# Adaptive-norm transformer blocks: four feed-forward layers and two attention layers

A Trainium2 kernel in Tile, and a series of changes to it. Each change is traced through the code, then its result is given.

The kernel runs the blocks ffn 0, even, ffn 1, ffn 2, odd and ffn 3 on 256 rows of width 1024. `pump` loads weights by DMA into the eight tiles of `slots` in job order. `prep` splits each piece into a high and a low F32R tile, on the scalar engine and on vector or gpsimd, and `mm3` multiplies them into PSUM, whose tags "acc" and "w" have four banks each. The modulation vectors are built in the background: `bg` advances `tick`, lets `due` run any finA or finB whose tick has come, then takes parts from `bgq` whose jobs lie below `lim` and `nxt[0]`. Tile orders readers and writers by data dependence, and a tile gets its slot at its first write.

## The inputs

The reference program's inputs, by name, type and shape:

~~~text
x: float32 [1, 256, 1024]
c: float32 [1, 1024]
t5_bias: float32 [32, 16]
ada_w: float32 [2, 1024, 9216]
ada_b: float32 [2, 9216]
norm_g: float32 [2, 3, 1024]
ffn_w_in: float32 [2, 2, 1024, 5504]
ffn_w_out: float32 [2, 2, 2752, 1024]
ev_w_in: float32 [1, 1024, 1720]
ev_w_out: float32 [1, 1024, 1024]
mla_q_norm_g: float32 [1, 256]
mla_kv_norm_g: float32 [1, 128]
mla_w_uq: float32 [1, 256, 768]
mla_w_ukv: float32 [1, 128, 1024]
mla_qk_g: float32 [1, 2, 96]
nsa_cmp_pe: float32 [1, 2, 32, 64]
nsa_cmp_w1: float32 [1, 2, 2048, 256]
nsa_cmp_w2: float32 [1, 2, 256, 64]
nsa_qk_g: float32 [1, 2, 64]
od_w_in: float32 [1, 1024, 3072]
od_w_out: float32 [1, 512, 1024]
dil_qk_g: float32 [1, 2, 64]
moba_qk_g: float32 [1, 2, 64]
~~~

## The kernel

This version passes the check below. Parts that the changes do not touch are left out, as marked.

~~~python
import math
from contextlib import ExitStack
import numpy as np
import concourse.bass as bass
import concourse.tile as tile
from concourse import mybir
from concourse._compat import with_exitstack
F32 = mybir.dt.float32
I32 = mybir.dt.int32
F32R = mybir.dt.float32r
AF = mybir.ActivationFunctionType
OP = mybir.AluOpType
AX = mybir.AxisListType
S = 256
D = 1024
DFF = 2752
EPS = 1e-6
NEG = -1e30
NS = 8
XN = 4
SLOT = 2048
HLN = 4
CP_ID, CP_MASK, CP_MC, CP_ROPE, CP_ONE, CP_FOLD, CP_SEL, CP_HM, CP_NEG, CP_W = 0, 128, 384, 416, 544, 576, 640, 768, 776, 806
NROW = 43
NCOPY = 32
R_N, R_D, R_M = 37, 39, 41
# ... lines 27 to 36 left out
):
    nc = tc.nc
    V, A, G, T = nc.vector, nc.scalar, nc.gpsimd, nc.tensor
    def AP(src, off, dims):
        return bass.AP(tensor=src.tensor, offset=src.offset + off, ap=[list(d) for d in dims])
    const = ctx.enter_context(tc.tile_pool(name="const", bufs=1))
    slots = ctx.enter_context(tc.tile_pool(name="slots", bufs=NS))
    hl = ctx.enter_context(tc.tile_pool(name="hl", bufs=HLN))
    keep = ctx.enter_context(tc.tile_pool(name="keep", bufs=1))
    small = ctx.enter_context(tc.tile_pool(name="small", bufs=4))
    psum = ctx.enter_context(tc.tile_pool(name="psum", bufs=4, space=bass.MemoryType.PSUM))
    dram = ctx.enter_context(tc.tile_pool(name="dram", bufs=1, space=bass.MemoryType.DRAM))
    ctx.enter_context(tc.manual_schedule())
    def acc():
        return psum.tile([128, 512], F32, tag="acc", name="acc")
    def wps():
        return psum.tile([128, 512], F32, tag="w", name="wps")
# ... lines 54 to 57 left out
    def add_job(name, parts):
        index[name] = len(jobs)
        jobs.append((name, parts))
        done_flags.append(False)
    live = []
    def pump():
        while nxt[0] < len(jobs):
# ... lines 65 to 74 left out
            t = slots.tile([128, SLOT], F32, name="slot")
# ... lines 76 to 80 left out
    def take(name):
        assert name in tiles, name
        front[0] = max(front[0], index[name])
        return tiles[name]
    def done(name):
        done_flags[index[name]] = True
        tiles.pop(name)
        pump()
# ... lines 89 to 93 left out
    def add_piece(name, src, dst, rows, cols, last):
        pieces.append((name, src, dst, rows, cols, last, phase[0]))
    def open_extra(pool, n, ph, w=1024):
        extra.update(pool=pool, n=n, phase=ph, w=w)
    def close_extra():
        assert not extra["live"]
        extra.update(n=0, phase=())
    owed = []
    split = [V]
    def settle():
        while owed:
            owed.pop(0)()
    def prep(later=False):
        if npre[0] >= len(pieces):
            return False
        name, src, dst, rows, cols, last, ph = pieces[npre[0]]
        if name not in tiles:
            return False
        if extra["live"] < extra["n"] and ph in extra["phase"]:
            pool = extra["pool"]
            extra["live"] += 1
        elif len(ready) - extra["live"] < HLN:
            pool = hl
        else:
            return False
        npre[0] += 1
        w = src(take(name))
        width = 1024 if pool is hl else extra["w"]
        h = pool.tile([128, width], F32R, tag="H", name="H")
        l = pool.tile([128, width], F32R, tag="L", name="L")
        hv, lv = dst(h[0:rows, 0:cols]), dst(l[0:rows, 0:cols])
        A.activation(hv, w, AF.Copy)
        eng = split[0]
        def rest():
            eng.tensor_tensor(lv, w, hv.bitcast(F32), op=OP.subtract)
            if last:
                done(name)
        ready.append((h, l, pool))
        if later:
            owed.append(rest)
        else:
            rest()
        return True
    def piece(i):
        settle()
        while len(ready) <= i:
            if not prep():
                bg_next()
        return ready[i][0:2]
    def pop(n=1, ahead=True):
        for _ in range(n):
            if ready.pop(0)[2] is not hl:
                extra["live"] -= 1
        while ahead and prep():
            pass
    def mm3(o, sh, sl, wh, wl, start, stop):
        T.matmul(o, lhsT=sh, rhs=wh, start=start, stop=False)
        T.matmul(o, lhsT=sh, rhs=wl, start=False, stop=False)
        T.matmul(o, lhsT=sl, rhs=wh, start=False, stop=stop)
    def ada_job(i, s, jhs=(0, 1)):
        for jh in jhs:
            add_job(("ada", i, s, jh), [(
                lambda t: t[:, 0:2048].rearrange("p (j c) -> p j c", j=4),
                AP(ada_w, i * D * 9 * D + jh * 4 * 9 * D + s * 512, [[8 * 9 * D, 128], [9 * D, 4], [1, 512]]))])
    WI = 2 * DFF
# ... lines 159 to 182 left out
    def u_piece(f, u, kp):
# ... lines 184 to 188 left out
        add_piece(("ab", f, c, kh),
                  lambda t: t[:, 0:2 * nk * width].rearrange("p (s k c) -> p k s c", s=2, k=nk)
                  [:, kk:kk + 2, :, 256 * h:256 * h + n],
                  lambda v: v.rearrange("p (k s c) -> p k s c", k=2, s=2), 128, 4 * n,
                  (h == 1 or u == 10) and kk + 2 == nk)
    def o_piece(f, u, ft):
        rows = 64 if (u, ft) == (10, 1) else 128
        add_piece(("o", f, u), lambda t: t[0:rows, 1024 * ft:1024 * ft + 1024], ident_dst, rows, 1024, ft == 1)
    def ffn_stream(f, ada, first=None):
        ada = list(ada)
        n = len(ada)
        share = [0, 1, 3, 5, 7, 8, 8] if first else [n * c // 5 for c in range(6)] + [n]
        phase[0] = f
        for c in range(6):
            for kh in range(4 if c < 5 else 2):
                if c == 0 and kh == 2 and first:
                    first()
                ab_job(f, c, kh)
            if c:
                o_job(f, 2 * c - 1)
            o_job(f, 2 * c)
            if f == 0 and c == 2:
                add_job("bias", lambda: write_bias())
            for a in ada[share[c]:share[c + 1]]:
                ada_job(*a)
        for u in range(11):
            if u == 0 and first:
                for uu in range(2):
                    for kp in range(2):
                        u_piece(f, uu, kp)
                for uu in range(2):
                    for kp in range(2, 4):
                        u_piece(f, uu, kp)
            elif not (u == 1 and first):
                for kp in range(4):
                    u_piece(f, u, kp)
            if 0 < u < 9:
                for ft in range(2):
                    o_piece(f, u - 1, ft)
        for u in range(8, 11):
            for ft in range(2):
                o_piece(f, u, ft)
    def norm_ada(n):
        i, b = divmod(n, 3)
        return [(i, 6 * b + s) for s in (0, 2, 1, 3)]
    def gate_ada(n):
        i, b = divmod(n, 3)
        return [(i, 6 * b + s) for s in (4, 5)]
    add_job("x", lambda: [nc.sync.dma_start(xs[t], AP(x_in, t * 128 * D, [[D, 128], [1, D]])) for t in range(2)])
    for a in norm_ada(0)[0:2]:
        ada_job(*a)
    plan_ada = {"f0": gate_ada(0) + norm_ada(1) + norm_ada(2)[0:2], "ev": gate_ada(1) + norm_ada(2)[2:4],
                "f1": gate_ada(2) + norm_ada(3) + norm_ada(4)[0:2], "f2": norm_ada(4)[2:4] + gate_ada(3) + norm_ada(5),
                "od": gate_ada(4), "f3": gate_ada(5)}
    ffn_stream(0, plan_ada["f0"], first=lambda: [ada_job(*a) for a in norm_ada(0)[2:4]])
    EVA = ((0, 2), (1, 0), (1, 2))
    EVC = (((0, 0, 416), (416, 928, 384)), ((0, 416, 512), (512, 1312, 408)))
    ev_ada = [(*a, (jh,)) for a in plan_ada["ev"] for jh in range(2)]
    for h in range(2):
        m = (800, 920)[h]
        phase[0] = ("ev", -1)[h]
        for kh in range(4):
            add_job(("evi", h, kh), [(
                lambda t, m=m, d=d, n=n: t[:, 0:2 * m].rearrange("p (k c) -> p k c", k=2)[:, :, d:d + n],
                AP(ev_w_in, kh * 256 * 1720 + c, [[1720, 128], [128 * 1720, 2], [1, n]])) for d, c, n in EVC[h]])
            for k in range(2):
                add_piece(("evi", h, kh), lambda t, k=k, m=m: t[:, m * k:m * k + m], ident_dst, 128, m, k == 1)
            if (h, kh) in EVA:
                ada_job(*ev_ada.pop(0))
    add_job(("uq",), [
# ... lines 259 to 268 left out
    for j in range(4):
# ... lines 270 to 274 left out
        for k in range(2):
            add_piece(("evo", j), lambda t, k=k: t[:, 1024 * k:1024 * k + 1024], ident_dst, 128, 1024, k == 1)
    ffn_stream(1, plan_ada["f1"])
    ffn_stream(2, plan_ada["f2"])
    od_ada = list(plan_ada["od"])
    for q in range(6):
        phase[0] = "od" if q < 2 else -1
        for kh in range(2):
            add_job(("odi", q, kh), [(
                lambda t: t[:, 0:2048].rearrange("p (k c) -> p k c", k=4),
                AP(od_w_in, kh * 512 * 3072 + (0, 1, 2, 4, 5, 3)[q] * 512, [[3072, 128], [128 * 3072, 4], [1, 512]]))])
            if q in (1, 3) and kh == 0:
                ada_job(*od_ada.pop(0))
            for k in range(2):
# ... lines 289 to 291 left out
    for j in range(2):
# ... lines 293 to 295 left out
        for k in range(2):
            add_piece(("odo", j), lambda t, k=k: t[:, 1024 * k:1024 * k + 1024], ident_dst, 128, 1024, k == 1)
    ffn_stream(3, plan_ada["f3"])
    xs = [keep.tile([128, D], F32, name=f"x{t}") for t in range(2)]
    cact = const.tile([128, 8], F32, name="cact")
    craw = const.tile([128, 8], F32, name="craw")
    cp = const.tile([128, CP_W], F32, name="cp")
    es0 = ExitStack()
    fp0 = es0.enter_context(tc.tile_pool(name="ffn0", bufs=2))
    setup_cm = tc.tile_pool(name="setup", bufs=1)
    setup = setup_cm.__enter__()
    rows = [setup.tile([n, 128], F32, name=f"rows{r}") for r, n in enumerate((72, 72, 48, NROW))]
# ... lines 308 to 315 left out
    ropeg = const.tile([128, 2, 32], F32, name="ropeg")
    vec = [const.tile([128, n], F32, name=f"vec{r}") for r, n in enumerate((72, 72, 48, NROW))]
    ones = const.tile([128, 1], F32, name="ones")
    onesr = const.tile([128, 128], F32R, name="onesr")
    V.memset(ones, 1.0)
    bias_c = const.tile([128, 2, 8, 15], F32, name="bias_c")
    scr = dram.tile([24, NCOPY, 384], F32, name="scr")
    t5x = setup.tile([33, 16], F32, name="t5x")
    t5r = setup.tile([128, 16], F32, name="t5r")
    t5d = setup.tile([128, 4, 8], F32, name="t5d")
    rb = setup.tile([16, 4, 384], F32, name="rb")
    oh = setup.tile([33, 1536], F32, name="oh")
    ohw = setup.tile([128, 496], F32, name="ohw")
# ... lines 329 to 347 left out
    def vcol(r):
        return vec[3][:, r:r + 1]
# ... lines 350 to 359 left out
    def rsqrt(r, v, n):
        t = small.tile([128, 40], F32, tag="rs", name="rs", bufs=2)[0:r.shape[0], 0:n]
# ... lines 362 to 369 left out
    def half_mean(v, m):
        V.tensor_scalar(v, v, 0.5 / m, 0.5 * EPS, op0=OP.mult, op1=OP.add)
    modS, modG, gates = {}, {}, {}
    def ada_steps(i, s, factor, eng):
        b, q = divmod(s, 6)
        n = 3 * i + b
        st = []
        first = n == 0 and q in (0, 2)
        def begin():
            st.append(small.tile([128, 512], F32, tag="ada", name="ada", bufs=3))
            if q >= 4:
                G.memset(st[0], 0.0)
                G.dma_start(st[0][0:1, :], AP(ada_b, i * 9 * D + s * 512, [[512, 1], [1, 512]]))
        def part(jh, js):
            if not st:
                begin()
            w = take(("ada", i, s, jh))[:, 0:2048].rearrange("p (j c) -> p j c", j=4)
            c4 = cact[:, 4 * jh:4 * jh + 4]
            a = st[0]
            if eng is V:
                for j in js:
                    if first and j == 3:
                        if jh == 0:
                            st.append(acc())
                        for c in range(4):
                            T.matmul(st[1][:, c:c + 1], lhsT=w[:, 3, 128 * c:128 * c + 128], rhs=c4[:, 3:4],
                                     start=jh == 0 and c == 0, stop=False, skip_group_check=True)
                    elif jh == 0 and j == 0 and q < 4:
                        V.tensor_scalar(a, w[:, j], c4[:, j:j + 1], None, op0=OP.mult)
                    else:
                        V.scalar_tensor_tensor(a, w[:, j], c4[:, j:j + 1], a, op0=OP.mult, op1=OP.add)
            else:
                G.tensor_tensor(w, w, c4[:, :, None].to_broadcast([128, 4, 512]), op=OP.mult)
                G.tensor_tensor(w[:, 0:2], w[:, 0:2], w[:, 2:4], op=OP.add)
                if jh == 0 and q < 4:
                    G.tensor_tensor(a, w[:, 0], w[:, 1], op=OP.add)
                else:
                    G.tensor_tensor(w[:, 0], w[:, 0], w[:, 1], op=OP.add)
                    G.tensor_tensor(a, a, w[:, 0], op=OP.add)
            if js[-1] == 3:
                done(("ada", i, s, jh))
        def finA():
            if q >= 4:
                st.extend(keep.tile([128, 512], F32R, tag="ytmp", name="ahl", bufs=2) for _ in range(2))
                A.activation(st[1], st[0], AF.Copy)
                owed.append(lambda: V.tensor_tensor(st[2], st[0], st[1].bitcast(F32), op=OP.subtract))
        def finB():
            settle()
            ps = st[1] if first else (acc if n == 0 and q < 4 else wps)()
            if q >= 4:
                if q == 4:
                    gates[n] = keep.tile([128, D], F32, tag="gate", name="gate", bufs=1)
                for z in range(2):
                    T.matmul(ps, lhsT=onesr, rhs=st[1 + z], start=z == 0, stop=z == 1)
                A.activation(gates[n][:, (q - 4) * 512:(q - 3) * 512], ps, AF.Copy, scale=factor)
                return
            for c in range(4):
                T.matmul(ps[:, c:c + 1], lhsT=st[0][:, 128 * c:128 * c + 128], rhs=ones,
                         start=c == 0 and not first, stop=c == 3, skip_group_check=True)
            bcol = vec[i][:, 4 * s:4 * s + 4]
            c0 = 4 * (q % 2)
            if q < 2:
                if n not in modS:
                    modS[n] = const.tile([128, 8], F32, name=f"modS{n}")
                V.tensor_tensor(modS[n][:, c0:c0 + 4], ps[:, 0:4], bcol, op=OP.add)
            else:
                if n not in modG:
                    modG[n] = const.tile([128, 8], F32, name=f"modG{n}")
                o = modG[n][:, c0:c0 + 4]
                V.scalar_tensor_tensor(o, ps[:, 0:4], 1.0, bcol, op0=OP.add, op1=OP.add)
                V.tensor_tensor(o, o, vec[2][:, 8 * n + c0:8 * n + c0 + 4], op=OP.mult)
        cut = ((0, 1), (2, 3)) if eng is V else ((0, 1, 2, 3),)
        return begin, [(("ada", i, s, jh), lambda jh=jh, js=js: part(jh, js)) for jh in range(2) for js in cut], finA, finB
    bgq, fins, tick = [], [], [0]
    TRE, TRF, TRO = 3, 4, 4
    SPL = (1, 0, 0)
    LB = nc.sync, nc.sync, nc.sync
    OF = (7, 8, 9, 10)
    TTJ = 5
    PRE = 1
    OG, FG, RG = 3, 4, 1
    C0, NT = 1, 3
    AHE, AHF, AHO = 1, 1, 1
    FB, FBG = 5, 5
    PA = 1, 1, 1, 1, 1, 1, 1, 1, 1, 1, 1, 1, 1, 1, 1, 1, 1, 1, 1, 0
    PB = 1, 1, 1, 1, 1, 1, 1, 1
    PO = 1, 1, 1, 1, 1, 1, 1, 1, 1, 1, 1, 0
    POB = 2
    def bg_fill(lst, eng=V):
        steps = [(3 * i + s // 6, ada_steps(i, s, 1.0 if (3 * i + s // 6) % 3 == 1 else 0.5, eng)) for i, s in lst]
        for z, (_, (_, parts, fa, fb)) in enumerate(steps):
            nb_ = steps[z + 1][1][0] if z + 1 < len(steps) and lst[z + 1][1] % 6 >= 4 else None
            def last(p=parts[-1][1], fa=fa, fb=fb, nb_=nb_, fbt=FBG if lst[z][1] % 6 >= 4 else FB):
                p()
                if nb_:
                    nb_()
                fins.append((tick[0] + 2, fa))
                fins.append((tick[0] + fbt, fb))
            for nm, p in parts[:-1]:
                bgq.append((index[nm], p))
            bgq.append((index[parts[-1][0]], last))
        if steps and lst[0][1] % 6 >= 4:
            steps[0][1][0]()
    def due(force=False):
        while fins and (force or fins[0][0] <= tick[0]):
            fins.pop(0)[1]()
    def bg(n=2):
        tick[0] += 1
        due()
        lim = index[pieces[npre[0]][0]] if npre[0] < len(pieces) else len(jobs)
        while bgq and n > 0 and bgq[0][0] < min(lim, nxt[0]):
            n -= 1
            bgq.pop(0)[1]()
    def bg_next():
        if len(fins) > 1:
            due(True)
        bgq.pop(0)[1]()
    def bg_flush():
        while bgq:
            bg_next()
        due(True)
    def xtile():
        return keep.tile([128, 1152], F32, tag="xn", name="xn", bufs=3)
    def norm_scale(t, v):
        r = small.tile([128, 1], F32, tag="nr", name="nr")
# ... lines 495 to 497 left out
        return xn
    def norm_turn(two, bank):
        pss = []
        for t, q, xn in two:
            pss.append(bank())
            for k in range(4):
                T.transpose(pss[-1][:, 128 * k:128 * k + 128], xn[:, (4 * q + k) * 128:(4 * q + k + 1) * 128], ident)
        return pss
    def norm_T(n, two, y, pss):
        yH, yL = y
        yts = []
        for z, ((t, q, _), ps) in enumerate(zip(two, pss)):
            yt = keep.tile([128, 4, 128], F32, tag="ytmp", name="ytmp", bufs=2)
# ... lines 511 to 523 left out
    def new_y():
        return tuple(keep.tile([128, 2, 8, 128], F32R, tag=f"y{z}", name=f"y{z}", bufs=1) for z in range(2))
    def ybuf(z, dtype=F32):
        return keep.tile([128, 2048], dtype, tag=f"y{z}", name=f"yb{z}", bufs=1)
    def residual(t, o, gate, last, ahead=0):
        ss = small.tile([128, 2], F32, tag="ss", name="ss")
        v = small.tile([128, 2], F32, tag="nv", name="nv")
        for h in range(2):
            sl = slice(512 * h, 512 * h + 512)
            tmp = keep.tile([128, 512], F32, tag="ytmp", name="rtmp", bufs=2)
# ... lines 534 to 547 left out
    class Block:
        def __init__(self, o, n):
            self.o, self.n, self.last = o, n, n == 5
            self.y = None
            self.xn = [None, None]
        def res(self, t, ahead=0):
            if t:
                split[0] = G if RG else V
                for _ in range(PRE):
                    prep()
                split[0] = V
            v = residual(t, self.o, gates[self.n], self.last, ahead)
            if not self.last:
                self.xn[t] = norm_scale(t, v)
        def tr(self, t, bank=wps):
            if self.last:
                return
            if self.y is None:
                self.y = new_y()
            two = [(t, q, self.xn[t]) for q in range(2)]
            norm_T(self.n + 1, two, self.y, norm_turn(two, bank))
    cnt = [0]
    def evac(dst, src):
# ... lines 571 to 581 left out
    def split_evac(dst, src):
        A.activation(dst[0], src, AF.Copy)
        V.tensor_tensor(dst[1], src, dst[0].bitcast(F32), op=OP.subtract)
    es12 = None
    def ffn(f, blk, ada, begin=None):
        n = (0, 2, 3, 5)[f]
        if not begin:
            bg_fill(ada)
        with (es0 if f == 0 else ExitStack()) as es:
            def more():
                if f != 2:
                    open_extra((es12 if f == 1 else es).enter_context(tc.tile_pool(name=f"hl{f}", bufs=XN)),
                               XN, (1, 2) if f == 1 else (f,))
            if not begin:
                more()
            fp = fp0 if f == 0 else es.enter_context(tc.tile_pool(name=f"ffn{f}", bufs=2))
            st = {}
            o = None
            def mmU(ab, t, kp, m, h, l):
                yH, yL = blk.y
                for kk in range(2):
                    k = 2 * kp + kk
# ... lines 604 to 606 left out
            def silu(u, ab, m, ts=(0, 1)):
                for t in ts:
                    s = fp.tile([128, 256], F32, tag="s", name="s", bufs=2)
                    A.activation(s[:, 0:m], ab[t][:, 0:m], AF.Silu)
                    gt = fp.tile([128, 256], F32, tag="g", name="g", bufs=4)
                    V.tensor_tensor(gt[:, 0:m], s[:, 0:m], ab[t][:, m:2 * m], op=OP.mult)
                    st[u, t] = gt
            def TT(u, ts, bank=wps):
                m = 256 if u < 10 else 192
                if ts[0] == 0:
                    st[u, "T"] = fp.tile([128, 2, 2, S], F32R, tag="gT", name="gT", bufs=3)
                gT = st[u, "T"]
                ps = bank()
                for ft in range(2):
                    mm = min(128, m - 128 * ft)
                    for t in ts:
                        T.transpose(ps[0:mm, 256 * ft + 128 * t:256 * ft + 128 * t + 128],
                                    st[u, t][:, 128 * ft:128 * ft + mm], ident)
                tsl = slice(128 * ts[0], 128 * ts[-1] + 128)
                if m == 256:
                    split_evac((gT[:, 0, :, tsl], gT[:, 1, :, tsl]),
                               ps.rearrange("p (f c) -> p f c", f=2)[:, :, tsl])
                else:
                    for ft, mm in ((0, 128), (1, 64)):
                        split_evac((gT[0:mm, 0, ft, tsl], gT[0:mm, 1, ft, tsl]),
                                   ps[0:mm, 256 * ft + 128 * ts[0]:256 * ft + 128 * ts[-1] + 128])
            def O(u, t, ft, h, l, qs=(0, 1)):
                mm = 64 if (u, ft) == (10, 1) else 128
                gT = st[u, "T"]
                tsl = slice(128 * t, 128 * t + 128)
                for q in qs:
                    sl = slice(512 * q, 512 * q + 512)
                    mm3(o[t][q], gT[0:mm, 0, ft, tsl], gT[0:mm, 1, ft, tsl], h[0:mm, sl], l[0:mm, sl],
                        u == 0 and ft == 0, u == 10 and ft == 1)
            def step():
                pop()
                bg(1)
            if begin:
                abs_ = begin(mmU)
                bg_fill(ada)
                for u in range(2):
                    silu(u, abs_[u], 256)
                late_setup()
            else:
                abs_ = [[wps(), wps()] for _ in range(2)]
                blk.res(1, AHF)
                for j in range(HLN + XN):
                    mmU(abs_[j // 4][0], 0, j % 4, 256, *piece(j))
                    if j == TRF:
                        piece(HLN + XN - 1)
                        blk.tr(1, acc)
                silu(0, abs_[0], 256, (0,))
                for j in range(HLN + XN):
# ... lines 660 to 670 left out
            o = [[acc(), acc()] for _ in range(2)]
            if begin:
                TT(0, (0, 1))
            for ft in range(2):
# ... lines 675 to 677 left out
            for u in range(2, 11):
                m = 256 if u < 10 else 192
                ab = [wps(), wps()]
                for kp in range(4):
                    for t in range(2):
# ... lines 683 to 687 left out
                if u == 10:
                    bg_flush()
                    break
                if begin and u == 8:
                    setup_cm.__exit__(None, None, None)
                    more()
                if u < 9:
                    for ft in range(2):
                        for t in range(2):
                            O(u - 1, t, ft, *piece(0))
                        step()
            nb = Block(o, n)
            for t in range(2):
                for j, (u, ft) in enumerate(((8, 0), (8, 1), (9, 0), (9, 1))):
                    split[0] = G if t and j < FG else V
                    O(u, t, ft, *piece(0 if t else j))
                    if t:
                        pop()
                    if j == 1:
                        TT(10, (t,))
                split[0] = V
                if t:
                    nb.tr(0)
                for q in range(2):
# ... lines 712 to 723 left out
        def __init__(self, tile_, n):
            super().__init__(tile_[:, b] for b in range(n))
            self.all = tile_[:, 0:n]
    def attention(ap, units, stile, lag, fill=lambda i: None):
# ... lines 728 to 730 left out
        def s0(i):
            u = units[i]
            st[i] = []
            for qT, kT, _, _ in u["br"]:
                ps = wps()
                T.matmul(ps[:, 0:128], lhsT=qT[:, 0:128], rhs=kT[:, 0:128], start=True, stop=True)
                T.matmul(ps[:, 128:384], lhsT=qT[:, 128:256], rhs=kT[:, 0:256], start=True, stop=True)
                st[i].append(ps)
        def logits(i):
            u = units[i]
            s = stile(len(u["br"]))
            nm = small.tile([128, 3, 2], F32, tag="nm", name="nm")
# ... lines 743 to 748 left out
            if u.get("joint", False):
                nj = small.tile([128, 2], F32, tag="nj", name="nj")
# ... lines 751 to 753 left out
        def exps(i):
            s, nm = st[i]
            den = small.tile([128, 3, 2], F32, tag="den", name="den")
# ... lines 757 to 761 left out
        def scale(i):
# ... lines 763 to 765 left out
            rd = small.tile([128, 3, 2], F32, tag="rd", name="rd")
# ... lines 767 to 787 left out
        def out_of(i):
            pt = ap.tile([128, nbmax, 384], F32, tag="PT", name="PT", bufs=2)
# ... lines 790 to 795 left out
        def s3(i):
            pair = [(units[j], st.pop(j), j % 2) for j in (i - 1, i)]
            o = acc()
            first = True
            if "extra" in units[i]:
                units[i]["extra"](o)
                first = False
            for b in range(nbmax):
                for z in range(2):
                    for u, pt, hp in pair:
# ... lines 806 to 809 left out
                        T.matmul(o[64 * hp:64 * hp + 64, 128 * z:256], lhsT=v[z], rhs=pt[:, b, 256 * z:256 + 128 * z],
                                 start=first and b == 0 and z == 0, stop=b == nb - 1 and z == 1,
                                 skip_group_check=True)
            st["o"] = (units[i]["dst"], o)
        def s4():
            if "o" in st:
                d, o = st.pop("o")
                split_evac(d() if callable(d) else d, o[:, 0:256])
# ... lines 818 to 820 left out
        for i in range(n + lag + 1):
            if i >= 2 + lag and (i - lag) % 2 == 0:
                s3(i - 1 - lag)
            if lag == 2 and 2 <= i < n + 2:
                turns(i - 2)
            if lag == 2 and i + 2 < n:
                s0(i + 2)
            if 1 <= i <= n:
                scale(i - 1)
            if i + 1 < n:
                logits(i + 1)
            if lag == 1 and 1 <= i <= n:
                turns(i - 1)
            if lag == 1 and i + 2 < n:
                s0(i + 2)
            if i < n:
# ... lines 837 to 842 left out
    def out_proj(oT, nj, n):
        o = [[acc(), acc()] for _ in range(2)]
        blk = Block(o, n)
        def mm(t, j, h, l, qr=(0, 1)):
            tsl = slice(128 * t, 128 * t + 128)
            sh, sl = oT(j)
            for q in qr:
                qs = slice(512 * q, 512 * q + 512)
                mm3(o[t][q], sh[:, tsl], sl[:, tsl], h[:, qs], l[:, qs], j == 0, j == nj - 1)
        for j in range(nj - HLN):
            for t in range(2):
                mm(t, j, *piece(0))
            pop()
        for t in range(2):
            for j in range(HLN - 1):
                split[0] = G if t and j < OG else V
                mm(t, nj - HLN + j, *piece(0 if t else j))
                if t:
                    pop()
            for q in range(2):
                mm(t, nj - 1, *piece(0 if t else HLN - 1), qr=(q,))
            split[0] = V
            if t:
                blk.tr(0)
                pop()
            else:
                blk.res(0)
        return blk
    def load_bias(dst, b0, eng):
        for a in range(0, 128, NCOPY):
            eng.dma_start(dst[a:a + NCOPY], AP(scr, b0 * NCOPY * 384 + 127 - a,
                                             [[383, NCOPY], [NCOPY * 384, dst.shape[1]], [1, 256]]))
    def even(blk, ada):
        bg_fill(ada)
        pa = [[acc(), acc()] for _ in range(2)]
        pb = []
        def mm(a, h, t, k, ph, pl):
            yH, yL = blk.y
            tsl = slice(128 * t, 128 * t + 128)
            for z, (d, _, n) in enumerate(EVC[h]):
                mm3(a[t][z][:, 0:n], yH[:, t, k], yL[:, t, k], ph[:, d:d + n], pl[:, d:d + n], k == 0, k == 7)
        def proj1(k0, k1):
            for k in range(k0, k1):
                for t in range(2):
                    mm(pb, 1, t, k, *piece(0))
                pop()
                bg(PB[k])
        with tc.tile_pool(name="hlev", bufs=4) as ph:
            open_extra(ph, 4, ("ev",), 800)
            blk.res(1, AHE)
            for k in range(8):
                mm(pa, 0, 0, k, *piece(k))
                if k == TRE:
                    piece(7)
                    blk.tr(1)
            for k in range(8):
                mm(pa, 0, 1, k, *piece(0))
                pop()
            close_extra()
        with tc.tile_pool(name="ev", bufs=1) as ep:
            vn = [ep.tile([128, 2, 128], F32, name=f"vn{t}") for t in range(2)]
            vml = [ep.tile([128, 8, 64], F32, name=f"vml{t}") for t in range(2)]
            qT = ep.tile([128, 4, S], F32, name="qTn")
            kT = ep.tile([128, 2, S], F32, name="kTn")
            gt = ep.tile([128, 2, 24], F32, name="gt")
            VB = ep.tile([128, 4, 2, 64], F32, name="VB")
            PcT = ep.tile([128, S], F32, name="PcT")
            hT = ep.tile([128, 128], F32, name="hT")
            cc = ep.tile([30, 2, 64], F32, name="cc")
            kcT = ep.tile([128, 2, 16], F32, name="kcT")
            Pc = ep.tile([128, 16, 16], F32, name="Pc")
            w2 = ep.tile([128, 2, 2, 64], F32, name="w2")
# ... lines 915 to 917 left out
            e1_cm = tc.tile_pool(name="ev1", bufs=1)
            e1 = e1_cm.__enter__()
            rtab = e1.tile([128, 2, 2, 2, 32], F32, name="rtab")
# ... lines 921 to 925 left out
            def rot(dst, src, nh, tab):
                t1 = e1.tile([128, 8, 32], F32, name="rot1", tag="rot1")
                t2 = e1.tile([128, 8, 32], F32, name="rot2", tag="rot2")
                G.tensor_tensor(t1[:, 0:nh], src, tab[:, None, 0, :].to_broadcast([128, nh, 32]), op=OP.mult)
                G.tensor_tensor(t2[:, 0:nh, 0:16], src[:, :, 16:32],
                                tab[:, None, 1, 0:16].to_broadcast([128, nh, 16]), op=OP.mult)
                G.tensor_tensor(t2[:, 0:nh, 16:32], src[:, :, 0:16],
                                tab[:, None, 1, 16:32].to_broadcast([128, nh, 16]), op=OP.mult)
                G.tensor_tensor(dst, t1[:, 0:nh], t2[:, 0:nh], op=OP.add)
            pb.extend([wps(), wps()] for _ in range(2))
            proj1(0, 2)
            c32 = ((0, 256, 256), (256, 384, 128), (384, 416, 32))
            cqn = [e1.tile([128, 416], F32, name=f"cqn{t}") for t in range(2)]
            kn = [ep.tile([128, 2, 128], F32, name=f"kn{t}") for t in range(2)]
            qn = ep.tile([128, 2, 4, 2, 64], F32, name="qn")
            jk = xtile()
            ss = small.tile([128, 2, 3], F32, tag="mss", name="mss")
            rr = small.tile([128, 2, 3], F32, tag="mrr", name="mrr")
# ... lines 944 to 957 left out
            krt = e1.tile([128, 2, 32], F32, name="krt")
            for t in range(2):
                rot(krt[:, t:t + 1], cqn[t][:, None, 384:416], 1, rtab[:, t, 1])
            proj1(2, 4)
            cT = e1.tile([128, 3, S], F32, name="cT")
            for q in range(3):
                ps = acc()
# ... lines 965 to 967 left out
            T4 = keep.tile([128, 4, S], F32, tag="gate", name="T4", bufs=1)
# ... lines 969 to 978 left out
            AA = xtile()[:, 0:1024].rearrange("p (v i a) -> p v i a", v=2, i=16)
# ... lines 980 to 998 left out
            ssq = small.tile([128, 2, 16], F32, tag="ssq", name="ssq")
            rq = small.tile([128, 2, 16], F32, tag="rq", name="rq")
# ... lines 1001 to 1011 left out
            for t in range(2):
                f = e1.tile([128, 8, 96], F32, name="qf", tag="qf", bufs=2)
# ... lines 1014 to 1031 left out
            ss = small.tile([128, 40], F32, tag="nss", name="nss", bufs=1)
            rr = small.tile([128, 40], F32, tag="nrr", name="nrr", bufs=1)
# ... lines 1034 to 1073 left out
            for t in range(2):
                kf.append(e1.tile([128, 8, 96], F32, name="kf", tag="kf", bufs=2))
# ... lines 1076 to 1094 left out
            with tc.tile_pool(name="ev2", bufs=1) as e2:
                oT = e2.tile([128, 4, 2, S], F32R, name="oT")
                ba = e2.tile([128, 8, 256], F32, name="ba")
                kcn = e2.tile([30, 2, 64], F32, name="kcn")
                Sc = e2.tile([128, 16, 15], F32, name="Sc")
                vrep = e2.tile([128, 64], F32, name="vrep")
                cm = e2.tile([128, 16], F32, name="cm")
                cd = e2.tile([128, 16], F32, name="cd")
                sk = e2.tile([30, 1], F32, name="sk")
                rk = e2.tile([30, 1], F32, name="rk")
                load_bias(ba, 0, LB[0])
                hold = {}
                def nsaT(t):
                    tsl = slice(128 * t, 128 * t + 128)
                    ps = acc()
                    for p in range(4):
                        T.transpose(ps[:, 128 * p:128 * p + 128], qn[:, t, p].rearrange("q g c -> q (g c)"), ident)
                    scaled_evac(qT[:, :, tsl], ps.rearrange("p (a c) -> p a c", a=4), gq["n"])
                    ps = acc()
                    for b in range(2):
                        T.transpose(ps[:, 128 * b:128 * b + 128], kn[t][:, b], ident)
                    scaled_evac(kT[:, :, tsl], ps[:, 0:256].rearrange("p (a c) -> p a c", a=2), gk["n"])
# ... lines 1117 to 1179 left out
                def c8():
                    V.tensor_copy(PcT, hold["p"][:, 0:256])
                chain = [c0, c1, c2, c3, c4, c5, c6, c7, c8]
                def fill(i):
# ... lines 1184 to 1186 left out
                        nsaT(i - NT)
                    if C0 <= i < C0 + 9:
                        chain[i - C0]()
                    bg(PA[i])
                    if i >= 13:
                        prep(True)
                gv = gt.rearrange("q t (h b) -> q h b t", b=3)
                o2 = []
                def dst2(p):
                    if not o2:
                        o2.append(ybuf(1, F32R).rearrange("p (j z c) -> p j z c", j=4, z=2))
                    return o2[0][:, p, 0, :], o2[0][:, p, 1, :]
                def mk2(p, g):
                    h = 4 * g + p
                    def extra_(o_):
                        T.matmul(o_[:, 0:256], lhsT=VB[:, p].rearrange("p g c -> p (g c)"), rhs=PcT, start=True,
                                 stop=False, skip_group_check=True)
# ... lines 1204 to 1211 left out
                def ring(nb_):
                    got = [free.pop(0) for _ in range(nb_)]
                    free.extend(got)
                    return [sx[x][:, b] for x, b in got]
                attention(e2, units + [mk2(p, g) for p in range(4) for g in range(2)], ring, 2, fill)
                bg_flush()
                return out_proj(lambda j: (oT[:, j, 0], oT[:, j, 1]) if j < 4 else
                                (o2[0][:, j - 4, 0], o2[0][:, j - 4, 1]), 8, 1)
    def odd(blk, ada):
        bg_fill(ada)
        def mm(a, t, kp, h, l):
            yH, yL = blk.y
            tsl = slice(128 * t, 128 * t + 128)
            for kk in range(2):
                k = 2 * kp + kk
                mm3(a[t], yH[:, t, k], yL[:, t, k], h[:, 512 * kk:512 * kk + 512],
                    l[:, 512 * kk:512 * kk + 512], k == 0, k == 7)
        a01 = [[acc(), acc()] for _ in range(2)]
        with tc.tile_pool(name="hlod", bufs=4) as ph:
            open_extra(ph, 4, ("od",))
            blk.res(1, AHO)
            for j in range(8):
                mm(a01[j // 4], 0, j % 4, *piece(j))
                if j == TRO:
                    piece(7)
                    blk.tr(1)
            for j in range(8):
                mm(a01[j // 4], 1, j % 4, *piece(0))
                pop()
            close_extra()
        with tc.tile_pool(name="od", bufs=1) as op_:
            oT = op_.tile([128, 4, 2, S], F32R, name="oTo")
            vt = [op_.tile([128, 16, 64], F32, name=f"vt{t}") for t in range(2)]
            qT = op_.tile([128, 8, S], F32, name="qTo")
            kT = op_.tile([128, 8, S], F32, name="kTo")
            ba = [op_.tile([128, 8, 256], F32, name="bao")]
# ... lines 1248 to 1252 left out
            def norms(*ca):
                ss = small.tile([128, 32], F32, tag="oss", name="oss", bufs=2)
                rr = small.tile([128, 32], F32, tag="orr", name="orr", bufs=2)
# ... lines 1256 to 1283 left out
            def proj(c):
                a = [(wps if c == 2 else acc)() for _ in range(2)]
                for kp in range(4):
                    for t in range(2):
                        mm(a, t, kp, *piece(0))
                    pop()
                    if c < 2 + POB:
                        bg(1)
                for cc in ((0, 1) if c == 2 else (c - 1,)):
                    trans(cc)
                norms((c, a))
            def trans(c):
                for qn, m, h0, kind in nat.pop(c, []):
                    for t in range(2):
                        ps = wps()
                        for j in range(m // 2):
                            T.transpose(ps[:, 128 * j:128 * j + 128],
# ... lines 1301 to 1311 left out
            with tc.tile_pool(name="od2", bufs=1) as o2:
# ... lines 1313 to 1315 left out
                def br(h):
                    hs_ = slice(64 * (h % 2), 64 * (h % 2) + 64)
                    return (qT[hs_, h // 2, :], kT[hs_, h // 2, :], ba[h % 4 // 2][:, 2 * (h // 4) + h % 2, :], [vt[t][:, h, :] for t in range(2)])
# ... lines 1319 to 1324 left out
                def ring(nb_):
                    r = turn_[nb_ == 1]
                    r.append(r.pop(0))
                    return r[-1]
                def fill(i):
                    bg(PO[i])
                attention(o2, units, ring, 2, fill)
                bg_flush()
            return out_proj(lambda j: (oT[:, j, 0], oT[:, j, 1]), 4, 4)
    def transpose_rows(r):
        n = rows[r].shape[0]
        ps = acc()
        T.transpose(ps[:, 0:n], rows[r], ident[0:n, 0:n])
        A.activation(vec[r], ps[:, 0:n], AF.Copy)
# ... lines 1339 to 1361 left out
    def startup(mmU):
        ab = [[wps(), wps()] for _ in range(2)]
        bg_fill(norm_ada(0))
        parts = [p for _, p in bgq]
        bgq.clear()
        ss = small.tile([128, 4], F32, tag="ss0", name="ss0", bufs=1)
        v = small.tile([128, 2], F32, tag="nv", name="nv")
        r = small.tile([128, 2], F32, tag="nr0", name="nr0", bufs=1)
        for t in range(2):
            for h in range(2):
                tmp = keep.tile([128, 512], F32, tag="ytmp", name="rtmp", bufs=2)
# ... lines 1373 to 1387 left out
        for q in range(2):
            due(True)
            norm_T(0, two[q], blk0.y, pss)
            if q == 0:
                piece(3)
# ... lines 1393 to 1402 left out
        return ab
    blk0 = Block(None, -1)
    blk0.y = new_y()
    blk = ffn(0, blk0, plan_ada["f0"], begin=startup)
    blk = even(blk, plan_ada["ev"])
    with ExitStack() as es12:
        blk = ffn(1, blk, plan_ada["f1"])
        blk = ffn(2, blk, plan_ada["f2"])
    blk = odd(blk, plan_ada["od"])
    ffn(3, blk, plan_ada["f3"])
def _bucket(dist):
    n = np.maximum(dist, 0)
    nf = np.maximum(n, 1).astype(np.float32)
    large = 16 + (np.log(nf / np.float32(16)) / np.float32(math.log(8.0)) * np.float32(16)).astype(np.int32)
    return np.where(n < 16, n, np.minimum(large, 31))
def _constants():
# ... lines 1419 to 1429 left out
    cp[:, CP_FOLD:CP_FOLD + 64] = np.kron(np.eye(2), np.tile(np.eye(32), (2, 1)))
# ... lines 1431 to 1447 left out
_INS = ['x', 'c', 't5_bias', 'ada_w', 'ada_b', 'norm_g', 'ffn_w_in', 'ffn_w_out', 'ev_w_in', 'ev_w_out',
        'mla_q_norm_g', 'mla_kv_norm_g', 'mla_w_uq', 'mla_w_ukv', 'mla_qk_g', 'nsa_cmp_pe', 'nsa_cmp_w1',
        'nsa_cmp_w2', 'nsa_qk_g', 'od_w_in', 'od_w_out', 'dil_qk_g', 'moba_qk_g']
_OUTS = [((1, 256, 1024), 'float32')]
def kernel(**inputs):
# ... lines 1453 to 1460 left out
    for name, a in every:
        a = _np.ascontiguousarray(a)
        arrays[f"in_{name}_dram"] = a
        args.append(nc.dram_tensor(f"in_{name}_dram", a.shape, _mybir.dt.from_np(a.dtype), kind="ExternalInput").ap())
    for i, (shape, dtype) in enumerate(_OUTS):
        dt = _mybir.dt.from_np(_np.dtype(dtype))
        args.append(nc.dram_tensor(f"out_{i}_dram", shape, dt, kind="ExternalOutput").ap())
# ... lines 1468 to 1472 left out
~~~

## The check

Each version is built for the chip and then run in the instruction-level simulator with its race detector on. The run must end, and the outputs must be finite and agree with the reference within bounds. A version can fail by a data race (a PSUM bank conflict among them), a semaphore race, a deadlock, NaN or inf, wrong values, a read of memory that it has not written, or a refusal by the build. The simulator fills memory that was never written with NaN and refuses most reads of bytes that still belong to an earlier tile. Tile gives a tile its slot at its first write; tiles of one tag take their slots in the order in which the code first writes them, while other ready work may be reordered; a deadlock over slots is found when the kernel is built.

## Change 1, to the kernel above

~~~diff
--- before.py
+++ after.py
@@ -237,11 +237,11 @@
     add_job("x", lambda: [nc.sync.dma_start(xs[t], AP(x_in, t * 128 * D, [[D, 128], [1, D]])) for t in range(2)])
     for a in norm_ada(0)[0:2]:
         ada_job(*a)
-    plan_ada = {"f0": gate_ada(0) + norm_ada(1) + norm_ada(2)[0:2], "ev": gate_ada(1) + norm_ada(2)[2:4],
+    plan_ada = {"f0": gate_ada(0) + norm_ada(1) + norm_ada(2)[0:2], "ev": norm_ada(2)[2:4] + gate_ada(1),
                 "f1": gate_ada(2) + norm_ada(3) + norm_ada(4)[0:2], "f2": norm_ada(4)[2:4] + gate_ada(3) + norm_ada(5),
                 "od": gate_ada(4), "f3": gate_ada(5)}
     ffn_stream(0, plan_ada["f0"], first=lambda: [ada_job(*a) for a in norm_ada(0)[2:4]])
-    EVA = ((0, 2), (1, 0), (1, 2))
+    EVA = ((0, 0), (0, 2), (1, 0), (1, 2))
     EVC = (((0, 0, 416), (416, 928, 384)), ((0, 416, 512), (512, 1312, 408)))
     ev_ada = [(*a, (jh,)) for a in plan_ada["ev"] for jh in range(2)]
     for h in range(2):
@@ -452,7 +452,8 @@
     AHE, AHF, AHO = 1, 1, 1
     FB, FBG = 5, 5
     PA = 1, 1, 1, 1, 1, 1, 1, 1, 1, 1, 1, 1, 1, 1, 1, 1, 1, 1, 1, 0
-    PB = 1, 1, 1, 1, 1, 1, 1, 1
+    PC = 1, 1, 1, 1, 1, 1, 1, 1
+    PB = 0, 0, 0, 0, 1, 1, 1, 1
     PO = 1, 1, 1, 1, 1, 1, 1, 1, 1, 1, 1, 0
     POB = 2
     def bg_fill(lst, eng=V):
@@ -898,6 +899,7 @@
             for k in range(8):
                 mm(pa, 0, 1, k, *piece(0))
                 pop()
+                bg(PC[k])
             close_extra()
         with tc.tile_pool(name="ev", bufs=1) as ep:
             vn = [ep.tile([128, 2, 128], F32, name=f"vn{t}") for t in range(2)]
~~~

The change puts the norm modulation jobs ahead of the gate jobs in plan_ada["ev"], adds an entry to EVA, calls bg(PC[k]) in the second projection loop of even and zeroes half of PB. Two things are to be checked: whether each job of ev_ada is still queued in the order bgq takes it, and whether finB never asks wps() for a bank while pb holds all four.

`ev_ada` lists the steps of `plan_ada["ev"]` with jh 0 before 1, and each `ev_ada.pop(0)` takes its front. `bg_fill(ada)` queues the same list in the same order. The four EVA jobs are both halves of steps 13 and 15, at rising indices, so the queue order holds.

`piece(7)` has prepared all eight pieces of h = 0 before the second loop, so `lim` lies past evi (0, 3) and both jobs of step 13 are open. `bg(PC[k])` at k = 0 to 3 takes its four parts, and call 4 files finB for call 4 + 5 = 9. The loop makes eight calls. Call 9 is `bg(PB[0])` in `proj1(0, 2)`: it takes no part, but `due` runs.

By then k = 0 has written all four `pb` tiles. finB (n = 2) asks `wps()` and waits for one of them. `pb` is released only after its matmuls at k == 7, which stand behind finB's on T, where `tc.manual_schedule()` keeps the written order. Neither side can move.

Verdict: it deadlocks.

Result: the version deadlocked.

~~~text
DeadlockException: Deadlock detected!
Tile wps_2246 (needed by I-2247, InstMatmult from kernel.py::427) is waiting for a slot of tag 'w' of pool 'psum' (bufs=4); all of that tag's slots are held by wps_2226, wps_2227, wps_2228, wps_2229.
Tile H_2264 (needed by I-2266, InstActivation from kernel.py::125) is waiting for a slot of tag 'H' (without tag= or offset=, a tile's tag is its name) of pool 'hl' (bufs=4); all of that tag's slots are held by H_2112, H_2132, H_2144, H_2242.
Tile slot_2268 (needed by I-2269, InstDMACopy from kernel.py::77) is waiting for a slot of tag 'slot' (without tag= or offset=, a tile's tag is its name) of pool 'slots' (bufs=8); all of that tag's slots are held by slot_2118, slot_2121, slot_2123, slot_2150, slot_2152, slot_2154, slot_2173, slot_2175.
[cut]
~~~

## Change 2, to the kernel above

~~~diff
--- before.py
+++ after.py
@@ -237,11 +237,11 @@
     add_job("x", lambda: [nc.sync.dma_start(xs[t], AP(x_in, t * 128 * D, [[D, 128], [1, D]])) for t in range(2)])
     for a in norm_ada(0)[0:2]:
         ada_job(*a)
-    plan_ada = {"f0": gate_ada(0) + norm_ada(1) + norm_ada(2)[0:2], "ev": gate_ada(1) + norm_ada(2)[2:4],
+    plan_ada = {"f0": gate_ada(0) + norm_ada(1) + norm_ada(2)[0:2], "ev": norm_ada(2)[2:4] + gate_ada(1),
                 "f1": gate_ada(2) + norm_ada(3) + norm_ada(4)[0:2], "f2": norm_ada(4)[2:4] + gate_ada(3) + norm_ada(5),
                 "od": gate_ada(4), "f3": gate_ada(5)}
     ffn_stream(0, plan_ada["f0"], first=lambda: [ada_job(*a) for a in norm_ada(0)[2:4]])
-    EVA = ((0, 2), (1, 0), (1, 2))
+    EVA = ((0, 1), (0, 2), (0, 3), (1, 0), (1, 1), (1, 2), (1, 3))
     EVC = (((0, 0, 416), (416, 928, 384)), ((0, 416, 512), (512, 1312, 408)))
     ev_ada = [(*a, (jh,)) for a in plan_ada["ev"] for jh in range(2)]
     for h in range(2):
@@ -415,7 +415,7 @@
                 owed.append(lambda: V.tensor_tensor(st[2], st[0], st[1].bitcast(F32), op=OP.subtract))
         def finB():
             settle()
-            ps = st[1] if first else (acc if n == 0 and q < 4 else wps)()
+            ps = st[1] if first else bank[0]()
             if q >= 4:
                 if q == 4:
                     gates[n] = keep.tile([128, D], F32, tag="gate", name="gate", bufs=1)
@@ -441,6 +441,7 @@
         cut = ((0, 1), (2, 3)) if eng is V else ((0, 1, 2, 3),)
         return begin, [(("ada", i, s, jh), lambda jh=jh, js=js: part(jh, js)) for jh in range(2) for js in cut], finA, finB
     bgq, fins, tick = [], [], [0]
+    bank = [acc]
     TRE, TRF, TRO = 3, 4, 4
     SPL = (1, 0, 0)
     LB = nc.sync, nc.sync, nc.sync
@@ -452,6 +453,7 @@
     AHE, AHF, AHO = 1, 1, 1
     FB, FBG = 5, 5
     PA = 1, 1, 1, 1, 1, 1, 1, 1, 1, 1, 1, 1, 1, 1, 1, 1, 1, 1, 1, 0
+    PC = 1, 1, 1, 1, 1, 1, 1, 1
     PB = 1, 1, 1, 1, 1, 1, 1, 1
     PO = 1, 1, 1, 1, 1, 1, 1, 1, 1, 1, 1, 0
     POB = 2
@@ -471,7 +473,7 @@
         if steps and lst[0][1] % 6 >= 4:
             steps[0][1][0]()
     def due(force=False):
-        while fins and (force or fins[0][0] <= tick[0]):
+        while fins and bank[0] and (force or fins[0][0] <= tick[0]):
             fins.pop(0)[1]()
     def bg(n=2):
         tick[0] += 1
@@ -641,8 +643,10 @@
             def step():
                 pop()
                 bg(1)
+            bank[0] = acc if begin else wps
             if begin:
                 abs_ = begin(mmU)
+                bank[0] = wps
                 bg_fill(ada)
                 for u in range(2):
                     silu(u, abs_[u], 256)
@@ -898,6 +902,7 @@
             for k in range(8):
                 mm(pa, 0, 1, k, *piece(0))
                 pop()
+                bg(PC[k])
             close_extra()
         with tc.tile_pool(name="ev", bufs=1) as ep:
             vn = [ep.tile([128, 2, 128], F32, name=f"vn{t}") for t in range(2)]
@@ -933,6 +938,7 @@
                                 tab[:, None, 1, 16:32].to_broadcast([128, nh, 16]), op=OP.mult)
                 G.tensor_tensor(dst, t1[:, 0:nh], t2[:, 0:nh], op=OP.add)
             pb.extend([wps(), wps()] for _ in range(2))
+            bank[0] = None
             proj1(0, 2)
             c32 = ((0, 256, 256), (256, 384, 128), (384, 416, 32))
             cqn = [e1.tile([128, 416], F32, name=f"cqn{t}") for t in range(2)]
@@ -958,6 +964,7 @@
             krt = e1.tile([128, 2, 32], F32, name="krt")
             for t in range(2):
                 rot(krt[:, t:t + 1], cqn[t][:, None, 384:416], 1, rtab[:, t, 1])
+            bank[0] = acc
             proj1(2, 4)
             cT = e1.tile([128, 3, S], F32, name="cT")
             for q in range(3):
@@ -1187,6 +1194,7 @@
                         nsaT(i - NT)
                     if C0 <= i < C0 + 9:
                         chain[i - C0]()
+                    bank[0] = wps
                     bg(PA[i])
                     if i >= 13:
                         prep(True)
~~~

The change puts the norm jobs first in the ev plan, lengthens EVA, adds bg(PC[k]) calls, and has finB take its PSUM tile from bank[0], with due idle while that is None. Two things are to be checked: whether bank[0] names a tag with a bank that can come free wherever finB runs, and whether steps held back by None fit in the three ada buffers.

Outside `even` the tag equals what the old expression gave: `startup` runs `norm_ada(0)` under acc, and later finBs in `ffn` take wps while `o` holds acc. In `even`, count `bg` calls from the second loop. Calls 1 to 4 take step 13's parts, whose jobs lie before evi (0, 3), so its finB is set for call 9 and calls 1 to 8 meet none. On calls 9 and 10, in `proj1(0, 2)`, `due` idles under None. Call 11 runs finB on acc: `pa` had its last matmul at k == 7 of the loop before, so its banks wait on no matmul of `proj1`. Later finBs in `proj1` take acc too, until `fill` sets wps inside `attention`, after `pb` has ended.

These loops take one part a call. Step 15's fourth part is the eighth overall, so `nb_` begins step 10 no sooner than call 8, which makes three buffers: 13, 15 and 10. Step 11 begins with the twelfth part, no sooner than call 12. On call 11 `due` has already run step 13's finB, whose matmuls free its buffer.

Verdict: it passes the check.

Result: the version passed the check.

## Change 3, on top of change 2

~~~diff
--- before.py
+++ after.py
@@ -415,7 +415,7 @@
                 owed.append(lambda: V.tensor_tensor(st[2], st[0], st[1].bitcast(F32), op=OP.subtract))
         def finB():
             settle()
-            ps = st[1] if first else bank[0]()
+            ps = st[1] if first else (acc if n == 0 and q < 4 else wps)()
             if q >= 4:
                 if q == 4:
                     gates[n] = keep.tile([128, D], F32, tag="gate", name="gate", bufs=1)
~~~

The change makes finB choose its PSUM tile by the old rule, acc for the first norm and wps otherwise, while bank[0] still decides when due may run. Two things are to be checked: whether every finB that due releases once bank[0] is acc finds a w bank not held by pb, and whether the startup steps get the same banks as before.

Step 13 takes its four parts on the first four `bg(PC[k])` calls of the second loop, so its finB is set for call 9. `bank[0] = None` stops `due` on calls 9 and 10. `bank[0] = acc` stands before `proj1(2, 4)`, so on call 11, at k = 2, `due` pops finB. There n = 2, `n == 0 and q < 4` is false, and the tile comes from `wps()`.

All four w banks are `pb`'s: k = 0 wrote them, and they are released only after the matmuls at k == 7. finB's matmul waits for a bank. The `pb` matmuls of k = 3 to 7 are written after it on T, and `tc.manual_schedule()` keeps T in the written order. So finB waits for `pb`, and `pb` waits behind finB.

In `startup`, the steps of `norm_ada(0)` have n = 0 and q from 0 to 3, so they still get acc or `st[1]`. That place holds, but the build cannot order the first one.

Verdict: it deadlocks.

Result: the version deadlocked.

~~~text
DeadlockException: Deadlock detected!
Tile wps_2347 (needed by I-2348, InstMatmult from kernel.py::427) is waiting for a slot of tag 'w' of pool 'psum' (bufs=4); all of that tag's slots are held by wps_2235, wps_2236, wps_2237, wps_2238.
Tile H_2367 (needed by I-2369, InstActivation from kernel.py::125) is waiting for a slot of tag 'H' (without tag= or offset=, a tile's tag is its name) of pool 'hl' (bufs=4); all of that tag's slots are held by H_2143, H_2251, H_2269, H_2343.
Tile ada_2377 (needed by I-2378, InstMemset from kernel.py::381) is waiting for a slot of tag 'ada' (without tag= or offset=, a tile's tag is its name) of pool 'small' (bufs=3); all of that tag's slots are held by ada_2105, ada_2160, ada_2195.
[cut]
~~~

## Change 4, on top of change 2

~~~diff
--- before.py
+++ after.py
@@ -241,7 +241,7 @@
                 "f1": gate_ada(2) + norm_ada(3) + norm_ada(4)[0:2], "f2": norm_ada(4)[2:4] + gate_ada(3) + norm_ada(5),
                 "od": gate_ada(4), "f3": gate_ada(5)}
     ffn_stream(0, plan_ada["f0"], first=lambda: [ada_job(*a) for a in norm_ada(0)[2:4]])
-    EVA = ((0, 1), (0, 2), (0, 3), (1, 0), (1, 1), (1, 2), (1, 3))
+    EVA = ((0, 2), (1, 0), (1, 2))
     EVC = (((0, 0, 416), (416, 928, 384)), ((0, 416, 512), (512, 1312, 408)))
     ev_ada = [(*a, (jh,)) for a in plan_ada["ev"] for jh in range(2)]
     for h in range(2):
@@ -453,6 +453,8 @@
     AHE, AHF, AHO = 1, 1, 1
     FB, FBG = 5, 5
     PA = 1, 1, 1, 1, 1, 1, 1, 1, 1, 1, 1, 1, 1, 1, 1, 1, 1, 1, 1, 0
+    PT = 1, 1, 1, 1, 0, 0, 0, 0
+    PD = 0, 0, 0, 0, 1, 1, 1, 1
     PC = 1, 1, 1, 1, 1, 1, 1, 1
     PB = 1, 1, 1, 1, 1, 1, 1, 1
     PO = 1, 1, 1, 1, 1, 1, 1, 1, 1, 1, 1, 0
@@ -585,7 +587,7 @@
         A.activation(dst[0], src, AF.Copy)
         V.tensor_tensor(dst[1], src, dst[0].bitcast(F32), op=OP.subtract)
     es12 = None
-    def ffn(f, blk, ada, begin=None):
+    def ffn(f, blk, ada, begin=None, then=()):
         n = (0, 2, 3, 5)[f]
         if not begin:
             bg_fill(ada)
@@ -700,6 +702,7 @@
                         for t in range(2):
                             O(u - 1, t, ft, *piece(0))
                         step()
+            bg_fill(then)
             nb = Block(o, n)
             for t in range(2):
                 for j, (u, ft) in enumerate(((8, 0), (8, 1), (9, 0), (9, 1))):
@@ -709,6 +712,8 @@
                         pop()
                     if j == 1:
                         TT(10, (t,))
+                    if then:
+                        bg(PT[4 * t + j])
                 split[0] = V
                 if t:
                     nb.tr(0)
@@ -876,8 +881,7 @@
         for a in range(0, 128, NCOPY):
             eng.dma_start(dst[a:a + NCOPY], AP(scr, b0 * NCOPY * 384 + 127 - a,
                                              [[383, NCOPY], [NCOPY * 384, dst.shape[1]], [1, 256]]))
-    def even(blk, ada):
-        bg_fill(ada)
+    def even(blk):
         pa = [[acc(), acc()] for _ in range(2)]
         pb = []
         def mm(a, h, t, k, ph, pl):
@@ -896,6 +900,7 @@
             blk.res(1, AHE)
             for k in range(8):
                 mm(pa, 0, 0, k, *piece(k))
+                bg(PD[k])
                 if k == TRE:
                     piece(7)
                     blk.tr(1)
@@ -1225,8 +1230,7 @@
                 bg_flush()
                 return out_proj(lambda j: (oT[:, j, 0], oT[:, j, 1]) if j < 4 else
                                 (o2[0][:, j - 4, 0], o2[0][:, j - 4, 1]), 8, 1)
-    def odd(blk, ada):
-        bg_fill(ada)
+    def odd(blk):
         def mm(a, t, kp, h, l):
             yH, yL = blk.y
             tsl = slice(128 * t, 128 * t + 128)
@@ -1411,12 +1415,12 @@
         return ab
     blk0 = Block(None, -1)
     blk0.y = new_y()
-    blk = ffn(0, blk0, plan_ada["f0"], begin=startup)
-    blk = even(blk, plan_ada["ev"])
+    blk = ffn(0, blk0, plan_ada["f0"], begin=startup, then=plan_ada["ev"])
+    blk = even(blk)
     with ExitStack() as es12:
         blk = ffn(1, blk, plan_ada["f1"])
-        blk = ffn(2, blk, plan_ada["f2"])
-    blk = odd(blk, plan_ada["od"])
+        blk = ffn(2, blk, plan_ada["f2"], then=plan_ada["od"])
+    blk = odd(blk)
     ffn(3, blk, plan_ada["f3"])
 def _bucket(dist):
     n = np.maximum(dist, 0)
~~~

The change fills the background queue for even and odd at the tail of the preceding ffn, adds bg calls there and in even's first loop, and shortens EVA. Two things are to be checked: whether no finA reached early holds ytmp buffers that residual or norm_T needs before its finB, and whether each finB in even runs with bank[0] naming a tag that can free a bank.

In the t = 0 pass of ffn 0's tail, the six `o_piece` entries of u = 8 to 10 are still unpopped. The extra pool takes four, so no more than two evi pieces fit in hl and `lim` is not beyond evi (0, 1). Step 13's job follows evi (0, 2), so `PT` takes nothing; in ffn 2 the od jobs follow odi (1, 0) and are shut out too. `finA` writes ytmp only if `q >= 4`, and steps 13 and 15 come first, so step 10's runs long after `blk.tr(1)`. The next `residual` follows `bg_flush()`.

In `even`, k = 4 and 5 of the first loop take step 13's first two parts. Its second job follows evi (1, 0) and opens with the second hl pop, on call 2 to 6 of the next loop, so finB is set for call 8 to 12. Call 8 precedes `pb`'s first write, on 9 and 10 `due` idles under None, and 11 and 12 take acc, `pa` being complete. Step 15 starts no sooner than call 10, so its finB comes no sooner than call 18, where `fill` has set wps.

Verdict: it passes the check.

Result: the version passed the check.

## Change 5, on top of change 4

~~~diff
--- before.py
+++ after.py
@@ -907,7 +907,6 @@
             for k in range(8):
                 mm(pa, 0, 1, k, *piece(0))
                 pop()
-                bg(PC[k])
             close_extra()
         with tc.tile_pool(name="ev", bufs=1) as ep:
             vn = [ep.tile([128, 2, 128], F32, name=f"vn{t}") for t in range(2)]
@@ -943,7 +942,6 @@
                                 tab[:, None, 1, 16:32].to_broadcast([128, nh, 16]), op=OP.mult)
                 G.tensor_tensor(dst, t1[:, 0:nh], t2[:, 0:nh], op=OP.add)
             pb.extend([wps(), wps()] for _ in range(2))
-            bank[0] = None
             proj1(0, 2)
             c32 = ((0, 256, 256), (256, 384, 128), (384, 416, 32))
             cqn = [e1.tile([128, 416], F32, name=f"cqn{t}") for t in range(2)]
~~~

The change removes the bg(PC[k]) call from even's second projection loop and the bank[0] = None line before proj1(0, 2). Two things are to be checked: whether no finB falls due in proj1(0, 2), where bank[0] is still wps and pb holds the w banks, and whether the later steps keep within the three ada buffers and write gates[1] only after T4 is finished with.

`bg(PD[k])` at k = 4 and 5 of the first loop takes two parts of step 13. Its second job follows evi (1, 0), where `lim` stands with eight pieces prepared, so k = 6 and 7 take none. The next calls are `proj1`'s eight. At k = 0 and 1, with evi (1, 0) and (1, 1) in hl, they take parts three and four; `due` runs before the parts and finds `fins` empty both times. finB is set five calls on, at k = 6, where `bank[0]` is acc and `pa` had its last matmul before `proj1`.

Step 15's job follows evi (1, 2), so its parts start no sooner than k = 2 and end no sooner than k = 5, where `nb_` begins step 10: buffers 13, 15 and 10. Step 11 begins no sooner than the second `fill` call, after k = 6 freed step 13's. Step 10's finB thus comes no sooner than the seventh `fill` call. `T4` is created ahead of `attention`, so the one "gate" slot goes from `T4` to `gates[1]`, whose readers follow `bg_flush()`.

Verdict: it passes the check.

Result: the version passed the check.

## Change 6, to the kernel above

~~~diff
--- before.py
+++ after.py
@@ -237,7 +237,7 @@
     add_job("x", lambda: [nc.sync.dma_start(xs[t], AP(x_in, t * 128 * D, [[D, 128], [1, D]])) for t in range(2)])
     for a in norm_ada(0)[0:2]:
         ada_job(*a)
-    plan_ada = {"f0": gate_ada(0) + norm_ada(1) + norm_ada(2)[0:2], "ev": gate_ada(1) + norm_ada(2)[2:4],
+    plan_ada = {"f0": gate_ada(0) + norm_ada(1) + norm_ada(2)[0:2], "ev": norm_ada(2)[2:4] + gate_ada(1),
                 "f1": gate_ada(2) + norm_ada(3) + norm_ada(4)[0:2], "f2": norm_ada(4)[2:4] + gate_ada(3) + norm_ada(5),
                 "od": gate_ada(4), "f3": gate_ada(5)}
     ffn_stream(0, plan_ada["f0"], first=lambda: [ada_job(*a) for a in norm_ada(0)[2:4]])
~~~

The change puts the two norm steps ahead of the two gate steps in plan_ada["ev"], leaving EVA and every bg call as they were. Two things are to be checked: whether the first norm step's finB, now due FB ticks after its last part, takes its wps() bank only after pb is released, and whether begin, called through nb_, finds one of the three ada buffers free.

`ev_ada.pop(0)` and the loop over what is left of `ev_ada` put eight half-step jobs at the same indices as in the version it starts from, and FB equals FBG, so each call takes a part of the step that now stands there. The first `bg` calls of `even` are `proj1`'s eight, one part each. Step 13's jobs follow evi (0, 2) and (1, 0), both below `lim` by then, so k = 0 to 3 take its parts and finB is set for call 4 + 5 = 9. `pb` gets its last matmuls at k == 7, before call 8. Call 9 is the first `bg(PA[i])`, inside `attention`, whose `s0` itself takes `wps()` tiles. The bank is taken after `pb`.

Steps 13 and 15 write their buffers in their first parts. `nb_` begins step 10 with step 15's fourth part, the eighth overall, no sooner than call 8: buffers 13, 15 and 10, three of three. It begins step 11 with the twelfth part, no sooner than call 12, after call 9 let finB read step 13's buffer for the last time. Three suffice.

Verdict: it passes the check.

Result: the version passed the check.

## Change 7, on top of change 6

~~~diff
--- before.py
+++ after.py
@@ -452,6 +452,7 @@
     AHE, AHF, AHO = 1, 1, 1
     FB, FBG = 5, 5
     PA = 1, 1, 1, 1, 1, 1, 1, 1, 1, 1, 1, 1, 1, 1, 1, 1, 1, 1, 1, 0
+    PC = 1, 1, 1, 1, 1, 1, 1, 1
     PB = 1, 1, 1, 1, 1, 1, 1, 1
     PO = 1, 1, 1, 1, 1, 1, 1, 1, 1, 1, 1, 0
     POB = 2
@@ -898,6 +899,7 @@
             for k in range(8):
                 mm(pa, 0, 1, k, *piece(0))
                 pop()
+                bg(PC[k])
             close_extra()
         with tc.tile_pool(name="ev", bufs=1) as ep:
             vn = [ep.tile([128, 2, 128], F32, name=f"vn{t}") for t in range(2)]
~~~

The change adds a tuple PC of ones and a bg(PC[k]) call after each pop() in even's second projection loop, so background parts may start before proj1. Two things are to be checked: whether lim and nxt let bg take only parts whose weights are in slots, and whether any finB that then falls due can get a w bank without waiting for matmuls on pb that come after it.

`bg` takes a part only if its job index is below `min(lim, nxt[0])`, where `lim` is the job of the first unprepared piece and `nxt[0]` counts issued jobs. Step 13's first job follows evi (0, 2), open once `piece(7)` has run. Its second follows evi (1, 0), open once two hl pops have let that job's two pieces in. No part runs ahead of its weights, so this place holds.

Calls 1 and 2 of the loop take two parts. Four of the eight pops are hl pops, so the second falls on call 2 to 6 and the fourth part on call 4 to 7. FB = 5 sets finB for call 9 to 12. Those calls are `proj1`'s k = 0 to 3.

At k = 0 `mm` has written all four `pb` tiles, which is the whole of tag "w". finB (n = 2) takes `wps()` and waits for one. `pb` is released after k == 7, whose matmuls are written behind finB's on T, and `tc.manual_schedule()` keeps T in the written order. The circle is closed.

Verdict: it deadlocks.

Result: the version deadlocked.

~~~text
DeadlockException: Deadlock detected!
Tile wps_2239 (needed by I-2240, InstMatmult from kernel.py::427) is waiting for a slot of tag 'w' of pool 'psum' (bufs=4); all of that tag's slots are held by wps_2219, wps_2220, wps_2221, wps_2222.
Tile H_2257 (needed by I-2259, InstActivation from kernel.py::125) is waiting for a slot of tag 'H' (without tag= or offset=, a tile's tag is its name) of pool 'hl' (bufs=4); all of that tag's slots are held by H_2118, H_2136, H_2148, H_2235.
Tile slot_2261 (needed by I-2262, InstDMACopy from kernel.py::77) is waiting for a slot of tag 'slot' (without tag= or offset=, a tile's tag is its name) of pool 'slots' (bufs=8); all of that tag's slots are held by slot_1811, slot_1917, slot_2003, slot_2124, slot_2126, slot_2128, slot_2154, slot_2156.
[cut]
~~~
